# A change to a kernel

A Trainium2 kernel in Tile. Each change is traced through the code before it is run; then its result is given, and at the end why.

## The reference

~~~python
import jax, jax.numpy as jnp
from jax import lax
import numpy as np
D_MODEL = 1024
BATCH = 1
SEQ = 1024
DEPTH = 1
D_MIX = 2 * D_MODEL
CONV_W = D_MIX // 4
CONV_K = 31
RET_W = D_MIX // 4
RET_HEADS = 4
RET_HD = RET_W // RET_HEADS
RET_CHUNK = 128
MLA_W = D_MIX // 2
MLA_HEADS = 8
MLA_V_HD = MLA_W // MLA_HEADS
MLA_NOPE = 128
MLA_ROPE = 64
MLA_Q_RANK = 384
MLA_KV_RANK = 256
ATTN_BLOCK = 128
ROPE_BASE = 10000.0
EPS = 1e-6
OFF_RET = 2 * CONV_W
OFF_QLAT = OFF_RET + 3 * RET_W
OFF_KVLAT = OFF_QLAT + MLA_Q_RANK
OFF_KROPE = OFF_KVLAT + MLA_KV_RANK
OFF_GATE = OFF_KROPE + MLA_ROPE
N_IN = OFF_GATE + D_MIX
SPLIT_POINTS = (OFF_RET, OFF_QLAT, OFF_KVLAT, OFF_KROPE, OFF_GATE)
kernel_name = "hybrid_conv_retention_mla_encoder"
def rmsnorm(x, g):
    xf = x.astype(jnp.float32)
    y = xf * lax.rsqrt(jnp.mean(xf * xf, axis=-1, keepdims=True) + EPS)
    return (y * g.astype(jnp.float32)).astype(x.dtype)
def rope_tables(seq, dim, dtype):
    inv = 1.0 / (ROPE_BASE ** (jnp.arange(0, dim, 2, dtype=jnp.float32) / dim))
    ang = jnp.arange(seq, dtype=jnp.float32)[:, None] * inv[None, :]
    ang = jnp.concatenate([ang, ang], axis=-1)
    return jnp.cos(ang).astype(dtype), jnp.sin(ang).astype(dtype)
def apply_rope(x, cos, sin):
    x1, x2 = jnp.split(x, 2, axis=-1)
    return x * cos + jnp.concatenate([-x2, x1], axis=-1) * sin
def conv_module(u, dw_w, dw_b, ln_g, ln_b):
    a, b = jnp.split(u, 2, axis=-1)
    h = a * jax.nn.sigmoid(b)
    h = lax.conv_general_dilated(
        h, dw_w[:, None, :].astype(h.dtype), window_strides=(1,),
        padding=[(CONV_K // 2, CONV_K // 2)],
        dimension_numbers=('NWC', 'WIO', 'NWC'),
        feature_group_count=CONV_W) + dw_b.astype(h.dtype)
    hf = h.astype(jnp.float32)
    mu = jnp.mean(hf, axis=-1, keepdims=True)
    var = jnp.mean(jnp.square(hf - mu), axis=-1, keepdims=True)
    hn = (hf - mu) * lax.rsqrt(var + EPS) * ln_g.astype(jnp.float32) + ln_b.astype(jnp.float32)
    return jax.nn.silu(hn).astype(u.dtype)
def retention_scan(q, k, v, log_g, strict):
    B, H, S, D = q.shape
    C = RET_CHUNK
    N = S // C
    qc = q.reshape(B, H, N, C, D)
    kc = k.reshape(B, H, N, C, D)
    vc = v.reshape(B, H, N, C, D)
    idx = jnp.arange(C, dtype=jnp.float32)
    diff = idx[:, None] - idx[None, :]
    mask = (diff > 0) if strict else (diff >= 0)
    decay_in = jnp.where(mask[None], jnp.exp(log_g[:, None, None] * jnp.maximum(diff, 0.0)[None]), 0.0)
    s = jnp.einsum('bhnid,bhnjd->bhnij', qc, kc) * decay_in[None, :, None]
    inner = jnp.einsum('bhnij,bhnjd->bhnid', s, vc)
    k_dec = jnp.exp(log_g[:, None] * (C - 1 - idx)[None, :])
    kv = jnp.einsum('bhnjd,bhnje->nbhde', kc * k_dec[None, :, None, :, None], vc)
    chunk_dec = jnp.exp(log_g * C)[None, :, None, None]
    def step(state, kv_n):
        return chunk_dec * state + kv_n, state
    _, prev = lax.scan(step, jnp.zeros((B, H, D, D), q.dtype), kv)
    q_dec = jnp.exp(log_g[:, None] * (idx + 1.0)[None, :])
    cross = jnp.einsum('bhnid,nbhde->bhnie', qc * q_dec[None, :, None, :, None], prev)
    return (inner + cross).reshape(B, H, S, D)
def retention_branch(u_qkv, decay_logit, cos, sin):
    B, S, _ = u_qkv.shape
    q, k, v = jnp.split(u_qkv, 3, axis=-1)
    q = q.reshape(B, S, RET_HEADS, RET_HD)
    k = k.reshape(B, S, RET_HEADS, RET_HD)
    v = v.reshape(B, S, RET_HEADS, RET_HD)
    q = apply_rope(q, cos[:, None, :], sin[:, None, :])
    k = apply_rope(k, cos[:, None, :], sin[:, None, :]) * (RET_HD ** -0.5)
    q, k, v = [t.transpose(0, 2, 1, 3).astype(jnp.float32) for t in (q, k, v)]
    log_g = jax.nn.log_sigmoid(decay_logit.astype(jnp.float32))
    flip = lambda t: jnp.flip(t, axis=2)
    o = retention_scan(q, k, v, log_g[0], False) + flip(
        retention_scan(flip(q), flip(k), flip(v), log_g[1], True))
    mu = jnp.mean(o, axis=-1, keepdims=True)
    var = jnp.mean(jnp.square(o - mu), axis=-1, keepdims=True)
    o = (o - mu) * lax.rsqrt(var + EPS)
    return o.transpose(0, 2, 1, 3).reshape(B, S, RET_W).astype(u_qkv.dtype)
def mla_branch(q_lat, kv_lat, k_rope_raw, qa_g, w_uq, kva_g, w_ukv, cos, sin):
    B, S, _ = q_lat.shape
    q = (rmsnorm(q_lat, qa_g) @ w_uq).reshape(B, S, MLA_HEADS, MLA_NOPE + MLA_ROPE)
    q_nope = q[..., :MLA_NOPE]
    q_rope = apply_rope(q[..., MLA_NOPE:], cos[:, None, :], sin[:, None, :])
    kv = (rmsnorm(kv_lat, kva_g) @ w_ukv).reshape(B, S, MLA_HEADS, MLA_NOPE + MLA_V_HD)
    k_nope = kv[..., :MLA_NOPE]
    v = kv[..., MLA_NOPE:]
    k_rope = apply_rope(k_rope_raw, cos, sin)
    scale = (MLA_NOPE + MLA_ROPE) ** -0.5
    nb = S // ATTN_BLOCK
    def to_blocks(t):
        return t.reshape(B, nb, ATTN_BLOCK, *t.shape[2:]).swapaxes(0, 1)
    def attend(blk):
        qn, qr = blk
        s = (jnp.einsum('bqhd,bkhd->bhqk', qn, k_nope)
             + jnp.einsum('bqhr,bkr->bhqk', qr, k_rope))
        p = jax.nn.softmax(s.astype(jnp.float32) * scale, axis=-1).astype(v.dtype)
        return jnp.einsum('bhqk,bkhd->bqhd', p, v)
    o = lax.map(attend, (to_blocks(q_nope), to_blocks(q_rope)))
    return o.swapaxes(0, 1).reshape(B, S, MLA_W)
def setup_inputs(seed: int = 0) -> dict:
    key = jax.random.key(seed)
    ks = jax.random.split(key, 16)
    f32 = jnp.float32
    nrm = lambda k, shape, s: jax.random.normal(k, shape, f32) * s
    base_logit = jnp.log(2.0 ** (5.0 + jnp.arange(RET_HEADS, dtype=f32)) - 1.0)
    return {
        "x": nrm(ks[0], (BATCH, SEQ, D_MODEL), 1.0),
        "norm_g": 1.0 + nrm(ks[1], (DEPTH, D_MODEL), 0.02),
        "w_in": nrm(ks[2], (DEPTH, D_MODEL, N_IN), D_MODEL ** -0.5),
        "conv_dw_w": nrm(ks[3], (DEPTH, CONV_K, CONV_W), CONV_K ** -0.5),
        "conv_dw_b": nrm(ks[4], (DEPTH, CONV_W), 0.02),
        "conv_ln_g": 1.0 + nrm(ks[5], (DEPTH, CONV_W), 0.02),
        "conv_ln_b": nrm(ks[6], (DEPTH, CONV_W), 0.02),
        "ret_decay_logit": base_logit[None, None, :] + nrm(ks[7], (DEPTH, 2, RET_HEADS), 0.1),
        "mla_qa_g": 1.0 + nrm(ks[8], (DEPTH, MLA_Q_RANK), 0.02),
        "mla_w_uq": nrm(ks[9], (DEPTH, MLA_Q_RANK, MLA_HEADS * (MLA_NOPE + MLA_ROPE)), MLA_Q_RANK ** -0.5),
        "mla_kva_g": 1.0 + nrm(ks[10], (DEPTH, MLA_KV_RANK), 0.02),
        "mla_w_ukv": nrm(ks[11], (DEPTH, MLA_KV_RANK, MLA_HEADS * (MLA_NOPE + MLA_V_HD)), MLA_KV_RANK ** -0.5),
        "w_out": nrm(ks[12], (DEPTH, D_MIX, D_MODEL), D_MIX ** -0.5),
        "final_g": 1.0 + nrm(ks[13], (D_MODEL,), 0.02),
    }
def reference(x, norm_g, w_in, conv_dw_w, conv_dw_b, conv_ln_g, conv_ln_b, ret_decay_logit,
              mla_qa_g, mla_w_uq, mla_kva_g, mla_w_ukv, w_out, final_g):
    S = x.shape[1]
    cos_r, sin_r = rope_tables(S, RET_HD, x.dtype)
    cos_m, sin_m = rope_tables(S, MLA_ROPE, x.dtype)
    for l in range(DEPTH):
        h = rmsnorm(x, norm_g[l])
        u = h @ w_in[l]
        u_conv, u_ret, u_q, u_kv, u_kr, u_gate = jnp.split(u, SPLIT_POINTS, axis=-1)
        y_conv = conv_module(u_conv, conv_dw_w[l], conv_dw_b[l], conv_ln_g[l], conv_ln_b[l])
        y_ret = retention_branch(u_ret, ret_decay_logit[l], cos_r, sin_r)
        y_mla = mla_branch(u_q, u_kv, u_kr, mla_qa_g[l], mla_w_uq[l], mla_kva_g[l], mla_w_ukv[l], cos_m, sin_m)
        y = jnp.concatenate([y_conv, y_ret, y_mla], axis=-1) * jax.nn.silu(u_gate)
        x = x + y @ w_out[l]
    return rmsnorm(x, final_g)
_drawn_inputs = setup_inputs
def setup_inputs(seed=0):
    import zlib
    import numpy as np
    out = dict(_drawn_inputs(seed))
    spreads = {}
    factors = {'norm_g': 4.117,
     'conv_dw_b': 8.0,
     'conv_ln_g': 8.0,
     'conv_ln_b': 8.0,
     'mla_qa_g': 8.0,
     'mla_kva_g': 8.0,
     'final_g': 2.739}
    for name, (base, spread) in spreads.items():
        noise = np.random.default_rng([zlib.crc32(name.encode()), seed]).standard_normal(out[name].shape)
        drawn = base * np.exp(spread * noise) if base else spread * noise
        out[name] = __import__('jax').numpy.asarray(drawn.astype(out[name].dtype))
    for name, factor in factors.items():
        out[name] = (out[name] * factor).astype(out[name].dtype)
    return out
~~~

## The kernel

This version passes the check below. Parts that the changes do not touch are left out, as marked.

~~~python
from contextlib import ExitStack
import numpy as np
import concourse.bass as bass
import concourse.tile as tile
from concourse import bass_isa, mybir
F32 = mybir.dt.float32
F32R = mybir.dt.float32r
AF = mybir.ActivationFunctionType
ALU = mybir.AluOpType
AX = mybir.AxisListType
ADD, SUB, MUL, MAX = ALU.add, ALU.subtract, ALU.mult, ALU.max
P = 128
S = 1024
D = 1024
KT = D // P
HS = 512
CONV_K = 31
HALO = CONV_K // 2
NC_CONV = 4
RH = 4
C = 128
NCH = S // C
MH = 8
QT = 3
KVT = 2
NG = 16
EPS = 1e-6
KSCALE = 128.0 ** -0.5
SM_SCALE = 192.0 ** -0.5
UW = 256
NU = 21
VH_BUFS = 10
K_BUFS, Q_BUFS = 4, 2
P_BUFS, PT_BUFS = 3, 2
NWA = 5
NYA = 5
LTB = 3
PRO = ["up", "pp", "pp", "pv", "S", "S"]
MAIN2 = ["pp", "pp"]
BG2 = ["qk", "up", "qk", "up", "qk", "pv"]
T18, T19 = 8, 8
XN = [4, 1, 1, 1, 1, 1, 1, 1]
LASTC = [(0, 0, 256), (1, 0, HS), (0, 256, HS)]
W2_BUFS = 11
NWARM = 12
V_G, V_CW, V_CB, V_LG, V_LB, V_QG, V_KG = 0, 8, 132, 136, 140, 144, 147
NV = 149
def body(tc, xT, x, w_in, w_uqn, w_uqr, w_uk, w_uv, w_out, vecs, decay, final_g,
         t_ret, t_mla, t_idx, t_iota, idm, out):
    nc = tc.nc
    act, dve, pool, pe, sp = nc.scalar, nc.vector, nc.gpsimd, nc.tensor, nc.sync
    def stt(eng, o, a, s, b, op0, op1):
        eng.scalar_tensor_tensor(o, a, s, b, op0=op0, op1=op1)
    def tt(eng, o, a, b, op):
        eng.tensor_tensor(o, a, b, op=op)
    def split_l(eng, lo, src, hi, scale=1.0):
        stt(eng, lo, src, scale, hi.bitcast(F32), MUL, SUB)
    root = ExitStack()
    const = root.enter_context(tc.tile_pool(name="const", bufs=1, side="left"))
    psx = ExitStack()
    psp = [psx.enter_context(tc.tile_pool(name="psum", bufs=1, space=bass.MemoryType.PSUM))]
    PSB = {"qk": 3, "pp": 2, "pv": 1, "up": 2}
    cnt = [0]
    def ps(tag, w=HS):
        cnt[0] += 1
        return psp[0].tile([P, w], F32, name=f"ps{cnt[0]}", tag=tag, bufs=PSB[tag])
    MAIN = ["qk", "pp", "qk", "pp", "qk"]
    BG = ["up", "up", "pv"]
    rr = {"m": 0, "b": 0}
    def ps_main():
        rr["m"] += 1
        return ps(MAIN[rr["m"] % len(MAIN)])
    def ps_bg():
        rr["b"] += 1
        return ps(BG[rr["b"] % len(BG)])
    def mk(pl, shape, dt=F32, tag=None, bufs=None):
        cnt[0] += 1
        kw = {} if bufs is None else {"bufs": bufs}
        return pl.tile(shape, dt, name=f"{tag}{cnt[0]}", tag=tag, **kw)
    r_dram = tc.dram_tile([S], F32, name="r_dram")
    g_dram = [tc.dram_tile([P, S], F32, name=f"g_dram{i}") for i in range(NG)]
    y_dram = [tc.dram_tile([P, S], F32, name=f"y_dram{i}") for i in range(NG)]
    l_dram = [tc.dram_tile([P, S], F32, name=f"l_dram{i}") for i in range(QT + KVT + 1)]
    vec = mk(const, [P, 160], tag="vec")[:, :NV]
    rcol = mk(const, [P, KT], tag="rcol")
    eps_c = mk(const, [P, 8], tag="epsc")
    pool.memset(eps_c, -0.5)
    cwh = mk(const, [P, 144], tag="cwh")[:, :NC_CONV * CONV_K]
    ones = mk(const, [P, P], tag="ones")
    pool.memset(ones, 1.0)
    def rsqrt_col(o, a, scale, eps):
        pool.tensor_scalar(o, a, scale, eps, op0=MUL, op1=ADD)
        n = o.shape[-1]
        pool.tensor_tensor(o, o, eps_c[:, :n], op=ALU.pow)
    p1x = ExitStack()
    p1 = p1x.enter_context(tc.tile_pool(name="p1", bufs=1, side="left"))
    xH = [mk(p1, [P, S], F32R, tag=f"xH{k}") for k in range(KT)]
    xL = [mk(p1, [P, S], F32R, tag=f"xL{k}") for k in range(KT)]
    rbc = mk(p1, [P, S], tag="rbc")
    edge = mk(root.enter_context(tc.tile_pool(name="edge", bufs=1, side="right")), [P, 24], tag="edge")
    pool.memset(edge, 0.0)
    r0x = ExitStack()
    r0 = r0x.enter_context(tc.tile_pool(name="r0", bufs=1, side="right"))
    cvx = ExitStack()
    cv = cvx.enter_context(tc.tile_pool(name="cv", bufs=1, side="right"))
    ssx = mk(cv, [P, S], tag="cm")
    def load_x(k, n):
        tf = mk(cv, [P, S + 2 * HALO], tag="hp", bufs=4)[:, :S] if k < 4 else mk(cv, [P, S], tag="acc", bufs=4)
        g = vec[:, V_G + k:V_G + k + 1]
        for i in range(n):
            c = slice(i * S // n, (i + 1) * S // n)
            sp.dma_start(tf[:, c], xT[k * P:(k + 1) * P, c])
            if k == 0 and i == 0:
                pool.dma_start(vec, vecs)
                w0[0][2](0, 1)
            act.activation(xH[k][:, c], tf[:, c], AF.Identity, scale=g)
            split_l(dve, xL[k][:, c], tf[:, c], xH[k][:, c], g)
        xraw.append(tf)
    def sq_x(k):
        tf = xraw[k]
        if k == 0:
            act.activation(ssx, tf, AF.Square)
        else:
            act.activation(tf, tf, AF.Square)
            tt(dve, ssx, ssx, tf, ADD)
    xraw = []
    def load_w(u, g, steps=()):
        hi = mk(p1, [P, 4, UW], F32R, tag="wh", bufs=4)
        lo = mk(p1, [P, 4, UW], F32R, tag="wl", bufs=4)
        t = mk(p1, [P, 4, UW], tag="wraw", bufs=2)
        def piece(a, b):
            sp.dma_start(t[:, a:b], w_in[u, g, :, a:b])
            act.copy(hi[:, a:b], t[:, a:b])
            split_l(dve, lo[:, a:b], t[:, a:b], hi[:, a:b])
        if steps is None:
            return hi, lo, piece
        sp.dma_start(t, w_in[u, g])
        act.copy(hi, t)
        split_l(dve, lo, t, hi)
        return hi, lo
    def load_unit(u):
        pr = [load_w(u, 0), load_w(u, 1)]
        return [(pr[k // 4][0][:, k % 4, :], pr[k // 4][1][:, k % 4, :]) for k in range(KT)]
    def mm3(o, sh, sl, mh, ml, first, last, skip=False):
        pe.matmul(o, sh, mh, start=first, stop=False, skip_group_check=skip)
        pe.matmul(o, sh, ml, start=False, stop=False, skip_group_check=skip)
        pe.matmul(o, sl, mh, start=False, stop=last, skip_group_check=skip)
    a_half = {}
    def ev_conv(ci, hp):
        def ev(t, h, o):
            hs = slice(h * HS, (h + 1) * HS)
            if t == 0:
                a = mk(cv, [P, HS], tag="ca", bufs=4)
                dve.tensor_tensor(a, o, rbc[:, hs], op=MUL)
                a_half[ci, h] = a
            else:
                b = mk(cv, [P, HS], tag="cb", bufs=2)
                dve.tensor_tensor(b, o, rbc[:, hs], op=MUL)
                act.activation(b, b, AF.Tanh, scale=0.5)
                stt(dve, hp[:, HALO + h * HS:HALO + (h + 1) * HS], b, 1.0, a_half[ci, h], ADD, MUL)
        return ev
    def ev_gate(gi):
        def ev(t, h, o):
            hs = slice(h * HS, (h + 1) * HS)
            a = mk(p1, [P, HS], tag="ga", bufs=2)
            dve.tensor_tensor(a, o, rbc[:, hs], op=MUL)
            act.activation(a, a, AF.Silu)
            sp.dma_start(g_dram[gi + t][:, hs], a)
        return ev
    gpool = [p1, "ga", 2]
    def ev_gate_t(gi):
        def ev(t, h, o):
            hs = slice(h * HS, (h + 1) * HS)
            a = mk(gpool[0], [P, HS], tag=gpool[1], bufs=gpool[2])
            gpool[:] = gpool[3:] + gpool[:3]
            stt(dve, a, o, 0.5, rbc[:, hs], MUL, MUL)
            act.activation(o, a, AF.Tanh)
            stt(dve, a, o, 1.0, a, ADD, MUL)
            sp.dma_start(g_dram[gi + t][:, hs], a)
        return ev
    bg = []
    def tick(n):
        while n > 0 and bg:
            g = bg.pop(0)
            try:
                next(g)
                n -= 1
                if g in rrobin:
                    bg.append(g)
                else:
                    bg.insert(0, g)
            except StopIteration:
                pass
    rrobin = []
    def drain():
        tick(1 << 30)
    def run_unit(u, w, ev, nxt, per, hook=None):
        res = None
        for t in range(2):
# ... lines 200 to 220 left out
    oz = ps("pv")
# ... lines 222 to 232 left out
        wh, wl = w0[k // 4][0][:, k % 4, :], w0[k // 4][1][:, k % 4, :]
# ... lines 234 to 245 left out
    for i in range(NC_CONV):
# ... lines 247 to 250 left out
        accs.append(mk(cv, [P, S], tag="acc", bufs=4))
    def row_rsqrt(ss, scale, eps, o, d, col=None):
        if col is None:
            col = mk(const, [P, 16], tag="rrc", bufs=2)[:, :KT]
# ... lines 255 to 275 left out
    act.activation(e1, e1, AF.Exp, scale=-1.0)
# ... lines 277 to 280 left out
    NT = 9
# ... lines 282 to 291 left out
    def conv_gen(ci):
        hp, acc = hps[ci], accs[ci]
        wv = cwh[:, ci * CONV_K:(ci + 1) * CONV_K]
        dve.tensor_scalar(acc, hp[:, 0:S], wv[:, 0:1], vec[:, V_CB + ci:V_CB + ci + 1], op0=MUL, op1=ADD)
        yield
        for j in range(1, CONV_K):
            stt(dve, acc, hp[:, j:j + S], wv[:, j:j + 1], acc, MUL, ADD)
            yield
        if ci > 0:
            tt(dve, cm, accs[0] if ci == 1 else cm, acc, ADD)
            yield
# ... lines 303 to 367 left out
    for ss, n, d in ((lss, 384.0, lq_dram), (lsk, 256.0, lk_dram)):
        row_rsqrt(ss, 1.0 / n, EPS, None, d)
    def trig(pl, tag):
        c, s_ = mk(pl, [P, S], tag=tag, bufs=2), mk(pl, [P, S], tag=tag, bufs=2)
        sp.dma_start(c, t_ret[0])
        sp.dma_start(s_, t_ret[1])
        tt(pool, c, c, rbc, MUL)
        tt(pool, s_, s_, rbc, MUL)
        return c, s_
    def ev_rope(dst, tr, tmp):
        cosr, sinr = tr
        def ev(t, h, o):
            hs = slice(h * HS, (h + 1) * HS)
            a, b = tmp()
            dve.tensor_tensor(a, o, cosr[:, hs], op=MUL)
            dve.tensor_tensor(b[0:64], o[64:128], sinr[64:128, hs], op=MUL)
            dve.tensor_tensor(b[64:128], o[0:64], sinr[0:64, hs], op=MUL)
            tt(pool, dst[:, t, hs], a, b, ADD)
        return ev
    def run_v(u, w, nxt, vN, per):
        res = None
        for sp2 in range(4):
# ... lines 390 to 418 left out
    rt = rtx.enter_context(tc.tile_pool(name="rt", bufs=1, reuse_waits="tile", side="right"))
# ... lines 420 to 422 left out
    def w2():
        return mk(rt, [P, HS], tag="w2", bufs=W2_BUFS)
    big = {"n": 0, "tile": None, "t": 0}
    def w2r(h):
        if h < 2:
            return mk(rt, [P, HS], F32R, tag="w2", bufs=W2_BUFS)
        i = big["n"] % 4
        big["n"] += 1
        if i == 0:
            big["t"] = (big["t"] + 1) % 3
            big["tile"] = mk(r0, [P, 2, S], F32R, tag=("v0", "k0", "q0")[big["t"]])
        return big["tile"][:, i // 2, i % 2 * HS:(i % 2 + 1) * HS]
# ... lines 435 to 442 left out
    act.activation(gC, lg, AF.Exp, scale=float(C))
# ... lines 444 to 459 left out
        for hf in range(2):
# ... lines 461 to 494 left out
        for hf in range(2):
# ... lines 496 to 557 left out
    def hook():
        drain()
        rtx.close()
        r0x.close()
        fin = root.enter_context(tc.tile_pool(name="fin", bufs=1, reuse_waits="tile", side="right"))
        la = latx.enter_context(tc.tile_pool(name="la", bufs=1, reuse_waits="tile", side="right"))
        wt = wtx.enter_context(tc.tile_pool(name="wt", bufs=1, reuse_waits="tile", side="right"))
        late.extend([fin, la, wt])
        lx = lxx.enter_context(tc.tile_pool(name="lx", bufs=1, reuse_waits="tile", side="right"))
        late.append(lx)
        gpool[:] = [wt, "xr", 1, wt, "xs", 1]
    late, latx, wtx, lxx = [], ExitStack(), ExitStack(), ExitStack()
    wn = run_unit(20, wn, ev_gate_t(14), 21, 14, hook)
    fin, la, wt, lx = late
# ... lines 572 to 575 left out
    def wload(src, n, w, tag):
        r = mk(wt, [P, HS], tag="wr", bufs=2)[:, :n * w].rearrange("p (n w) -> p n w", n=n)
        hi = mk(wt, [P, n, w], F32R, tag="wh" + tag)
        lo = mk(wt, [P, n, w], F32R, tag="wl" + tag)
        sp.dma_start(r, src)
        act.copy(hi, r)
        split_l(dve, lo, r, hi)
        return hi, lo
    def lw_k(h):
        return wload(w_uk[h], KVT, P, "k")
    def lw_q(h):
        return wload(w_uqn[h], QT, P, "q")
    def lw_r(p):
        return wload(w_uqr[p], QT, P, "r")
    def lw_v(p):
        return wload(w_uv[p], KVT, 256, "v")
    def half(i):
        return slice(i * HS, (i + 1) * HS)
    def row_bc(pl, tag, d, h):
        t = mk(pl, [P, HS], tag=tag)
        sp.dma_start(t, d[half(h)].rearrange("(o s) -> o s", o=1).to_broadcast([P, HS]))
        return t
    krt, rows = [], {}
    def lat_rows(h):
        rows[1, h] = row_bc(fin, "rb", lk_dram, h)
        rows[0, h] = row_bc(wt, "xh", lq_dram, h)
    def lat(i, h):
        pl, tag, n = LT.pop(0)
        LT.append((pl, tag, n))
        t = mk(pl, [P, HS], tag=tag, bufs=n)
        sp.dma_start(t, l_dram[i][:, half(h)])
        g = vec[:, V_QG + i:V_QG + i + 1]
        tt(dve, t, t, rows[int(i >= QT), h], MUL)
        act.activation(lH[i][:, half(h)], t, AF.Identity, scale=g)
        split_l(dve, lL[i][:, half(h)], t, lH[i][:, half(h)], g)
    LT = [(lx, "lt", LTB)] * LTB + [(fin, "osb", 2), (fin, "g", 2)] * 2
# ... lines 612 to 614 left out
    W = {("k", 0): lw_k(0)}
# ... lines 616 to 630 left out
    psp[0] = root.enter_context(tc.tile_pool(name="psa", bufs=1, space=bass.MemoryType.PSUM, reuse_waits="tile"))
# ... lines 632 to 634 left out
    at = atx.enter_context(tc.tile_pool(name="at", bufs=1, reuse_waits="tile", side="left"))
# ... lines 636 to 638 left out
    PRO_ = list(PRO)
    def sc(tag, bufs, dt=F32):
        return mk(at, [P, HS], dt, tag=tag, bufs=bufs)
    def g_kr():
        for h in range(2):
            o = ps_up()
            pe.matmul(o, i2, krt[h], start=True, stop=True)
            act.copy(K2[0:64, half(h)], o[0:64])
            act.copy(K3[64:128, half(h)], o[64:128])
            split_l(dve, K2[64:128, half(h)], o[64:128], K3[64:128, half(h)])
            split_l(dve, K3[0:64, half(h)], o[0:64], K2[0:64, half(h)])
    def ps_up():
        tag = PRO_.pop(0) if PRO_ else "up"
        return ps(tag, 2 * HS)[:, :HS] if tag == "S" else ps(tag)
    def up3(w, lat, n, hf):
        o = ps_up()
        for k in range(n):
            mm3(o, w[0][:, k, :], w[1][:, k, :], lH[lat + k][:, half(hf)], lL[lat + k][:, half(hf)], k == 0, k == n - 1)
        return o
    def g_k(h, hf):
        o = up3(W["k", h], QT, KVT, hf)
        hi, lo = sc("kH", K_BUFS, F32R), sc("kL", K_BUFS, F32R)
        act.copy(hi, o)
        split_l(dve, lo, o, hi)
        kk[h, hf] = hi, lo
    def g_q(h, hf):
        o = up3(W["q", h], 0, QT, hf)
        hi, lo = sc("qH", Q_BUFS, F32R), sc("qL", Q_BUFS, F32R)
        act.activation(hi, o, AF.Identity, scale=SM_SCALE)
        split_l(dve, lo, o, hi, SM_SCALE)
        qq[h, hf] = hi, lo
    rst = {}
    def g_r(p, hf):
        o = up3(W["r", p], 0, QT, hf)
        xr = mk(wt, [P, HS], tag="xr")
        xs = mk(wt, [P, HS], tag="xs")
        act.copy(xr, o)
        for q in range(4):
            s0 = (q ^ 1) * 32
            sp.dma_start(xs[q * 32:(q + 1) * 32], xr[s0:s0 + 32])
        rst[p, hf] = xr, xs
    def g_r2(p, hf):
        xr, xs = rst.pop((p, hf))
        tt(pool, xr, xr, cosm[:, half(hf)], MUL)
        tt(pool, xs, xs, sinm[:, half(hf)], MUL)
        tt(pool, xr, xr, xs, ADD)
        xh = mk(wt, [P, HS], F32R, tag="xh")
        act.copy(xh, xr)
        a, b = sc("QA", 3, F32R), sc("QB", 3, F32R)
        split_l(dve, a[0:64], xr[0:64], xh[0:64])
        split_l(dve, b[0:64], xr[64:128], xh[64:128])
        act.copy(a[64:128], xh[0:64].bitcast(F32))
        act.copy(b[64:128], xh[64:128].bitcast(F32))
        q2[2 * p, hf], q2[2 * p + 1, hf] = a, b
    def g_v(p, i):
        wh, wl = W["v", p]
        o = ps_up()
        for j in range(2):
            st = 2 * i + j
            for k in range(KVT):
                ss = slice(st * P, (st + 1) * P)
                mm3(o[:, j * 256:(j + 1) * 256], lH[QT + k][:, ss], lL[QT + k][:, ss], wh[:, k, :], wl[:, k, :],
                    k == 0, k == KVT - 1)
        for j in range(2):
            kt = 2 * i + j
            oj = o[:, j * 256:(j + 1) * 256]
            hi = mk(at, [P, 256], F32R, tag="vH", bufs=VH_BUFS)
            lo = mk(at, [P, 256], F32R, tag="vL", bufs=VH_BUFS)
            act.copy(hi, oj)
            split_l(dve, lo, oj, hi)
            vv[p, kt] = hi, lo
    class Unit:
        def __init__(self, u):
            self.h, self.qh = u // 2, u % 2
            self.rs = mk(at, [P, 32], tag="rs", bufs=2)[:, :4]
            self.p = []
            self.PT = [None, None]
        def qk(self, i):
            t, j = i // 2, i % 2
            if j == 0:
                self.S = ps("S", 2 * HS)
            kh, kl = kk[self.h, j]
            qh, ql = qq[self.h, self.qh]
            Q2 = q2[self.h, self.qh]
            ts = slice(t * P, (t + 1) * P)
            o = self.S[:, half(j)]
            pe.matmul(o, qh[:, ts], kh, start=True, stop=False)
            pe.matmul(o, qh[:, ts], kl, start=False, stop=False)
            pe.matmul(o, ql[:, ts], kh, start=False, stop=False)
            pe.matmul(o, Q2[:, ts], K2[:, half(j)], start=False, stop=False)
            pe.matmul(o, Q2[:, ts], K3[:, half(j)], start=False, stop=True)
            if j == 1:
                nm = mk(at, [P, 8], tag="nm", bufs=4)[:, :1]
                dve.tensor_reduce(nm, self.S, axis=AX.X, op=MAX, negate=True)
                p = mk(at, [P, S], tag="P", bufs=P_BUFS)
                act.activation(p, self.S, AF.Exp, bias=nm, accum_out=self.rs[:, t:t + 1])
                self.p.append(p)
        def tr(self, t, j):
            if t == 0:
                self.PT[j] = [mk(at, [P, 4, HS], F32R, tag=g, bufs=PT_BUFS) for g in ("PH", "PL")]
            ph, pl = (v[:, :, t * P:(t + 1) * P] for v in self.PT[j])
            o = ps("pp")
            for c in range(4):
                pe.transpose(o[:, c * P:(c + 1) * P], self.p[t][:, (4 * j + c) * P:(4 * j + c + 1) * P], ident)
            o = o.rearrange("p (c q) -> p c q", c=4)
            act.copy(ph, o)
            split_l(dve, pl, o, ph)
        def norm(self):
            i = self.h * 2 + self.qh
            self.g = mk(fin, [P, HS], tag="g", bufs=2)
            sp.dma_start(self.g, g_dram[8 + self.h][:, half(self.qh)])
            dve.reciprocal(self.rs, self.rs)
            d = tc.dram_tile([HS], F32, name=f"rs_dram{i}")
            c = ps("pp")
            pe.transpose(c[:4, :P], self.rs, ident)
            row = mk(at, [4, P], tag="rr", bufs=2)
            act.copy(row, c[:4, :P])
            sp.dma_start(d.rearrange("(t p) -> t p", p=P), row)
            rb = mk(fin, [P, HS], tag="rb", bufs=1)
            sp.dma_start(rb, d.rearrange("(o s) -> o s", o=1).to_broadcast([P, HS]))
            tt(pool, self.g, self.g, rb, MUL)
        def pvs(self, j):
            if j == 0:
                self.pv = ps("pv")
            p, c = self.h // 2, (self.h % 2) * P
            ph, pl = self.PT[j]
            for i in range(4):
                vh, vl = vv[p, 4 * j + i]
                mm3(self.pv, vh[:, c:c + P], vl[:, c:c + P], ph[:, i], pl[:, i], j + i == 0, j + i == 4)
        def fin(self):
            o = mk(fin, [P, HS], tag="osb", bufs=2)
            tt(dve, o, self.pv, self.g, MUL)
            sp.dma_start(y_dram[8 + self.h][:, half(self.qh)], o)
    g_k(0, 0)
    g_r(0, 0)
    lat_rows(1)
    lat(3, 1)
    lat(4, 1)
    g_kr()
    g_q(0, 0)
    g_v(0, 0)
    g_r2(0, 0)
    g_k(0, 1)
    for i in range(QT):
        lat(i, 1)
    g_r(0, 1)
    g_r2(0, 1)
    lxx.close()
    sxx = ExitStack()
    def slot_plan(u):
        p, r = u // 4, u % 4
        a, b = 2 * p, 2 * p + 1
        last = p == MH // 2 - 1
        if r == 0:
            return {0: [lambda: W.update({("k", b): lw_k(b)}), lambda: g_q(a, 1)],
                    4: [lambda: g_v(p, 1)], 5: [lambda: g_v(p, 2)],
                    6: [lambda: W.update({("q", b): lw_q(b)})],
                    7: [lambda: g_v(p, 3)]}
        if r == 1:
            d = {0: [lambda: g_k(b, 0)], 1: [lambda: g_k(b, 1)], 4: [lambda: g_q(b, 0)]}
            if not last:
                d[2] = [lambda: W.update({("r", p + 1): lw_r(p + 1)})]
                d[6] = [lambda: g_r(p + 1, 0)]
                d[7] = [lambda: W.update({("v", p + 1): lw_v(p + 1)})]
            return d
        if r == 2:
            d = {0: [lambda: g_q(b, 1)]}
            if not last:
                d[1] = [lambda: g_r2(p + 1, 0), lambda: W.update({("k", a + 2): lw_k(a + 2)})]
                d[4] = [lambda: g_k(a + 2, 0)]
                d[5] = [lambda: W.update({("q", a + 2): lw_q(a + 2)})]
                d[6] = [lambda: g_k(a + 2, 1)]
            return d
        if last:
            return {}
        return {0: [lambda: g_r(p + 1, 1)], 1: [lambda: g_v(p + 1, 0)], 4: [lambda: g_q(a + 2, 0)],
                5: [lambda: g_r2(p + 1, 1)]}
    fg_y = {}
    NUN = 2 * MH
    prev = None
    for u in range(NUN):
        cur = Unit(u)
        plan = slot_plan(u)
        if u == NUN - 1:
            sxx.close()
            wtx.close()
            latx.close()
            pax = ExitStack()
            pa = pax.enter_context(tc.tile_pool(name="pa", bufs=1, reuse_waits="tile", side="right"))
            woH = [mk(pa, [P, D], F32R, tag=f"woH{k}") for k in range(NWA)]
            woL = [mk(pa, [P, D], F32R, tag=f"woL{k}") for k in range(NWA)]
            rp = [pa, 1, 1]
            def wo_load(k):
                t = mk(rp[0], [P, D], tag="wor", bufs=rp[1])
                sp.dma_start(t, w_out[k * P:(k + 1) * P, :])
                act.copy(woH[k], t)
                split_l(dve, woL[k], t, woH[k])
            def y_load(hf, k):
                if rp[0] is not pa and k % 2:
                    t = mk(fin, [P, HS], tag="g", bufs=2)
                else:
                    t = mk(rp[0], [P, HS], tag="yr", bufs=rp[2])
                pool_ = pa if k % 8 < NYA else rp[0]
                hi = mk(pool_, [P, HS], F32R, tag=f"yh{k % 8}")
                lo = mk(pool_, [P, HS], F32R, tag=f"yl{k % 8}")
                sp.dma_start(t, y_dram[k][:, half(hf)])
                act.copy(hi, t)
                split_l(dve, lo, t, hi)
                fg_y[hf, k] = hi, lo
            plan = {1 + k: [lambda k=k: wo_load(k), lambda k=k: y_load(0, k)] for k in range(NWA)}
        for i in range(8):
            cur.qk(i)
            t, j = (i // 2 - 1) % 4, i % 2
            if i < 2:
                if prev:
                    prev.tr(t, j)
                    if j == 1:
                        prev.norm()
            else:
                if prev and i in (2, 3):
                    prev.pvs(j)
                cur.tr(t, j)
                if prev and i == 3:
                    prev.fin()
            for f in plan.get(i, []):
                f()
        prev = cur
    SB = [("S",), ("S",), ("pp", "pp"), ("pv", "up")]
    def bank_pair(i):
        if i < 2:
            o = ps("S", 2 * HS)
            return [o[:, half(c)] for c in range(2)]
        return [ps(a) for a in SB[i]]
    prev.tr(3, 0)
    prev.tr(3, 1)
    prev.norm()
    ob = [bank_pair(i) for i in range(2)]
    def wo_mm(st, k, c, a=0, b=HS):
        yh, yl = fg_y[st // 4, k]
        ss = slice((st % 4) * P, (st % 4 + 1) * P)
        cs = slice(c * HS + a, c * HS + b)
        mm3(ob[st % 4][c][:, a:b], yh[:, ss], yl[:, ss], woH[k][:, cs], woL[k][:, cs], k == 0, k == NG - 1, st == 7)
    for k in range(NWA):
        for st in range(2):
            for c in range(2):
                wo_mm(st, k, c)
    prev.pvs(0)
    prev.pvs(1)
    prev.fin()
    atx.close()
    pb = root.enter_context(tc.tile_pool(name="pb", bufs=1, reuse_waits="tile", side="left"))
    rp[:] = [pb, 2, 2]
    woH += [mk(pb, [P, D], F32R, tag=f"woH{k}") for k in range(NWA, NG)]
    woL += [mk(pb, [P, D], F32R, tag=f"woL{k}") for k in range(NWA, NG)]
    fg = mk(pb, [P, D], tag="fg")
    for k in range(NWA, 8):
        wo_load(k)
        y_load(0, k)
    ob += [bank_pair(i) for i in range(2, 4)]
    for k in range(NWA):
        for st in range(2, 4):
            for c in range(2):
                wo_mm(st, k, c)
    for k in range(NWA, 8):
        for st in range(4):
            for c in range(2):
                wo_mm(st, k, c)
        wo_load(k + 3)
        y_load(0, k + 3)
    for k in range(11, NG):
        wo_load(k)
        y_load(0, k)
    sp.dma_start(fg, final_g.to_broadcast([P, D]))
    def finish(st):
        z = mk(pb, [P, D], tag="z", bufs=2)
        sp.dma_start(z, x[st * P:(st + 1) * P, :])
        s2 = mk(pb, [P, 4], tag="s2", bufs=2)
        s1 = mk(pb, [P, 2], tag="s1", bufs=2)
        o2 = ob[st % 4]
        ch = [(0, 0, HS), (1, 0, HS)] if st < 7 else LASTC
        for i, (c, a, b) in enumerate(ch):
            for k in range(8, NG):
                wo_mm(st, k, c, a, b)
            zc = z[:, c * HS + a:c * HS + b]
            tt(dve, zc, o2[c][:, a:b], zc, ADD)
            sq = mk(fin, [P, HS], tag="osb", bufs=2)[:, :b - a]
            act.activation(sq, zc, AF.Square, accum_out=s2[:, i:i + 1])
            zf = o2[c][:, a:b] if st == 7 else zc
            tt(dve, zf, zc, fg[:, c * HS + a:c * HS + b], MUL)
            if 0 < i < len(ch) - 1:
                tt(pool, s2[:, i:i + 1], s2[:, i - 1:i], s2[:, i:i + 1], ADD)
            if i == len(ch) - 2:
                pool.tensor_scalar(s1[:, 0:1], s2[:, i:i + 1], 1.0 / D, EPS, op0=MUL, op1=ADD)
        i = len(ch) - 1
        stt(dve, s1[:, 1:2], s2[:, i:i + 1], 1.0 / D, s1[:, 0:1], MUL, ADD)
        pool.tensor_tensor(s1[:, 1:2], s1[:, 1:2], eps_c[:, :1], op=ALU.pow)
        for c in range(2):
            zf = o2[c] if st == 7 else z[:, half(c)]
            if c == 0:
                act.activation(z[:, half(c)], zf, AF.Identity, scale=s1[:, 1:2])
            else:
                dve.tensor_scalar(z[:, half(c)], zf, s1[:, 1:2], None, op0=MUL)
            sp.dma_start(out[st * P:(st + 1) * P, half(c)], z[:, half(c)])
    for st in range(4):
        finish(st)
    for k in range(8):
        y_load(1, k)
    for st in range(4, 8):
        ob[st % 4] = bank_pair(st % 4)
        for c in range(2):
            for k in range(8):
                wo_mm(st, k, c)
        if st == 7:
            for k in range(8, NG):
                y_load(1, k)
    for st in range(4, 8):
        finish(st)
    pax.close()
    root.close()
def _tables():
    f = np.float32
    pos = np.arange(S, dtype=f)
    def cs(dim):
        inv = (f(1.0) / (f(10000.0) ** (np.arange(0, dim, 2, dtype=f) / f(dim)))).astype(f)
        ang = (pos[:, None] * inv[None, :]).astype(f)
        ang = np.concatenate([ang, ang], axis=-1)
        return np.cos(ang).astype(f), np.sin(ang).astype(f)
    c, s = cs(128)
    sgn = np.where(np.arange(128) < 64, 1.0, -1.0).astype(f)
    t_ret = np.stack([c.T, (s * sgn).T])
    c, s = cs(64)
    sg = np.where(np.arange(64) < 32, -1.0, 1.0).astype(f)
    ss = s * sg
    t_mla = np.stack([np.concatenate([c, c], 1).T * f(SM_SCALE), np.concatenate([ss, ss], 1).T * f(SM_SCALE),
                      np.concatenate([c, ss], 1).T])
    i = np.arange(128, dtype=f)
    t_idx = np.stack([np.maximum(i[None, :] - i[:, None], 0), np.maximum(i[:, None] - i[None, :], 0)], axis=1)
    t_iota = np.zeros((128, 2, 128), f)
    t_iota[:, 0, :] = i[None, :] + 1
    t_iota[:, 1, 0] = i
    t_iota[:, 1, 1] = 127 - i
    eye = np.eye(128, dtype=f)
    e2 = np.tile(np.eye(64, dtype=f), (2, 2))
    idm = np.stack([eye, e2])
    return [np.ascontiguousarray(a.astype(f)) for a in (t_ret, t_mla, t_idx, t_iota, idm)]
def _cols():
    r = lambda a, n: list(range(a, a + n))
    cols = []
    for t in range(4):
# ... lines 988 to 997 left out
def layout(inputs):
    a = {k: np.asarray(v) for k, v in inputs.items()}
    x = a["x"][0]
    def pt(v):
        return np.ascontiguousarray(v.reshape(-1, 128).T)
    def kp(v, w):
        return v.reshape(-1, P, v.shape[1] // w, w).transpose(2, 1, 0, 3)
# ... lines 1005 to 1011 left out
    res = dict(
        xT=x.T, x=x, w_in=a["w_in"][0][:, _cols()].reshape(2, 4, P, NU, UW).transpose(3, 0, 2, 1, 4),
        w_uqn=kp(uq[:, :, :128].reshape(384, 1024), P), w_uqr=kp(uq[:, :, 128:].reshape(384, 512), P),
        w_uk=kp(ukv[:, :, :128].reshape(256, 1024), P), w_uv=kp(ukv[:, :, 128:].reshape(256, 1024), 256),
        w_out=a["w_out"][0], vecs=vecs, decay=a["ret_decay_logit"][0].reshape(1, 8),
        final_g=a["final_g"].reshape(1, 1024),
        t_ret=t_ret, t_mla=t_mla, t_idx=t_idx, t_iota=t_iota, idm=idm)
    return {k: np.ascontiguousarray(v) for k, v in res.items()}
def kernel(**inputs):
    import concourse.bacc as _bacc
    from concourse.bass_utils import run_bass_kernel_spmd as _run
    arrays = layout(inputs)
    nc = _bacc.Bacc("TRN2", target_bir_lowering=False, num_devices=1)
    feeds, args = {}, {}
    for name, v in arrays.items():
        feeds[f"in_{name}_dram"] = v
        args[name] = nc.dram_tensor(f"in_{name}_dram", v.shape, mybir.dt.from_np(v.dtype), kind="ExternalInput").ap()
    o = nc.dram_tensor("out_0_dram", (S, D), F32, kind="ExternalOutput").ap()
    with tile.TileContext(nc, schedule_with_timeline_sim=True) as tc:
        body(tc, out=o, **args)
    r = _run(nc, [feeds], core_ids=[0])
    return r.results[0]["out_0_dram"].reshape(1, S, D)
~~~

## The check

Each version is built for the chip and then run in the instruction-level simulator with its race detector on. The run must end, and the outputs must be finite and agree with the reference within bounds. A version can fail by a data race, a semaphore race, a deadlock, NaN or inf, wrong values, a read of memory that it has not written, or a refusal by the build. The simulator fills memory that was never written with NaN and refuses most reads of bytes that still belong to an earlier tile. Tile gives a tile its slot at its first write; tiles of one tag take their slots in the order in which the code first writes them, while other ready work may be reordered; a deadlock over slots is found when the kernel is built.

## Change 1, to the kernel above

~~~diff
--- before.py
+++ after.py
@@ -32,15 +32,12 @@
 VH_BUFS = 10
 K_BUFS, Q_BUFS = 4, 2
 P_BUFS, PT_BUFS = 3, 2
-NWA = 5
-NYA = 5
 LTB = 3
 PRO = ["up", "pp", "pp", "pv", "S", "S"]
 MAIN2 = ["pp", "pp"]
 BG2 = ["qk", "up", "qk", "up", "qk", "pv"]
 T18, T19 = 8, 8
 XN = [4, 1, 1, 1, 1, 1, 1, 1]
-LASTC = [(0, 0, 256), (1, 0, HS), (0, 256, HS)]
 W2_BUFS = 11
 NWARM = 12
 V_G, V_CW, V_CB, V_LG, V_LB, V_QG, V_KG = 0, 8, 132, 136, 140, 144, 147
@@ -81,6 +78,8 @@
     g_dram = [tc.dram_tile([P, S], F32, name=f"g_dram{i}") for i in range(NG)]
     y_dram = [tc.dram_tile([P, S], F32, name=f"y_dram{i}") for i in range(NG)]
     l_dram = [tc.dram_tile([P, S], F32, name=f"l_dram{i}") for i in range(QT + KVT + 1)]
+    wt_dram = [tc.dram_tile([P, D], F32, name=f"wt_dram{i}") for i in range(16)]
+    yc_dram = [tc.dram_tile([P, HS], F32, name=f"yc_dram{i}") for i in range(32)]
     vec = mk(const, [P, 160], tag="vec")[:, :NV]
     rcol = mk(const, [P, KT], tag="rcol")
     eps_c = mk(const, [P, 8], tag="epsc")
@@ -785,6 +784,32 @@
     g_r2(0, 1)
     lxx.close()
     sxx = ExitStack()
+    sx = sxx.enter_context(tc.tile_pool(name="sx", bufs=1, reuse_waits="tile", side="right"))
+    def w_comb(k):
+        a, b = mk(sx, [P, D], tag="sc", bufs=3), mk(sx, [P, D], tag="sc", bufs=3)
+        for r, t in ((k, a), (k + 8, b)):
+            for n in range(2):
+                sp.dma_start(t[:, half(n)], w_out[r * P:(r + 1) * P, half(n)])
+        b11, b12, b21, b22 = a[:, half(0)], a[:, half(1)], b[:, half(0)], b[:, half(1)]
+        tt(pool, b11, b12, b11, SUB)
+        tt(pool, b12, b22, b12, SUB)
+        tt(pool, b22, b22, b11, SUB)
+        tt(pool, b21, b21, b22, SUB)
+        for i, t in enumerate((a, b)):
+            for n in range(2):
+                sp.dma_start(wt_dram[2 * k + i][:, half(n)], t[:, half(n)])
+    def y_comb(k, a, b):
+        a11, a21, a12, a22 = a[:, half(0)], a[:, half(1)], b[:, half(0)], b[:, half(1)]
+        for t, r, hf in ((a11, k, 0), (a21, k, 1), (a12, k + 8, 0), (a22, k + 8, 1)):
+            sp.dma_start(t, y_dram[r][:, half(hf)])
+        tt(pool, a22, a21, a22, ADD)
+        tt(pool, a21, a11, a21, SUB)
+        tt(pool, a11, a22, a11, SUB)
+        tt(pool, a12, a12, a11, SUB)
+        for i, t in enumerate((a22, a11, a21, a12)):
+            sp.dma_start(yc_dram[4 * k + i], t)
+    def y_bg(k):
+        y_comb(k, mk(sx, [P, D], tag="sc", bufs=3), mk(sx, [P, D], tag="sc", bufs=3))
     def slot_plan(u):
         p, r = u // 4, u % 4
         a, b = 2 * p, 2 * p + 1
@@ -813,7 +838,6 @@
             return {}
         return {0: [lambda: g_r(p + 1, 1)], 1: [lambda: g_v(p + 1, 0)], 4: [lambda: g_q(a + 2, 0)],
                 5: [lambda: g_r2(p + 1, 1)]}
-    fg_y = {}
     NUN = 2 * MH
     prev = None
     for u in range(NUN):
@@ -825,27 +849,37 @@
             latx.close()
             pax = ExitStack()
             pa = pax.enter_context(tc.tile_pool(name="pa", bufs=1, reuse_waits="tile", side="right"))
-            woH = [mk(pa, [P, D], F32R, tag=f"woH{k}") for k in range(NWA)]
-            woL = [mk(pa, [P, D], F32R, tag=f"woL{k}") for k in range(NWA)]
-            rp = [pa, 1, 1]
-            def wo_load(k):
-                t = mk(rp[0], [P, D], tag="wor", bufs=rp[1])
-                sp.dma_start(t, w_out[k * P:(k + 1) * P, :])
-                act.copy(woH[k], t)
-                split_l(dve, woL[k], t, woH[k])
-            def y_load(hf, k):
-                if rp[0] is not pa and k % 2:
-                    t = mk(fin, [P, HS], tag="g", bufs=2)
-                else:
-                    t = mk(rp[0], [P, HS], tag="yr", bufs=rp[2])
-                pool_ = pa if k % 8 < NYA else rp[0]
-                hi = mk(pool_, [P, HS], F32R, tag=f"yh{k % 8}")
-                lo = mk(pool_, [P, HS], F32R, tag=f"yl{k % 8}")
-                sp.dma_start(t, y_dram[k][:, half(hf)])
+            grp = [pa]
+            def operand(src_, k, g, tag):
+                t = mk(grp[-1], [P, HS], tag="raw", bufs=3)
+                hi = mk(grp[g], [P, HS], F32R, tag=f"{tag}h{k}")
+                lo = mk(grp[g], [P, HS], F32R, tag=f"{tag}l{k}")
+                sp.dma_start(t, src_)
                 act.copy(hi, t)
                 split_l(dve, lo, t, hi)
-                fg_y[hf, k] = hi, lo
-            plan = {1 + k: [lambda k=k: wo_load(k), lambda k=k: y_load(0, k)] for k in range(NWA)}
+                return hi, lo
+            def wo(k, n):
+                return w_out[k * P:(k + 1) * P, half(n)]
+            def yo(k, hf):
+                return y_dram[k][:, half(hf)]
+            def wc(k, i):
+                return wt_dram[2 * k + i // 2][:, half(i % 2)]
+            def yc(k, i):
+                return yc_dram[4 * k + i]
+            SRC = {1: lambda k: (yo(k, 0), wo(k, 0)), 7: lambda k: (yc(k, 2), wc(k, 1)),
+                   2: lambda k: (yo(k + 8, 0), wo(k + 8, 0)), 6: lambda k: (yc(k, 1), wc(k, 3)),
+                   4: lambda k: (yo(k + 8, 1), wc(k, 2)), 5: lambda k: (yc(k, 0), wc(k, 0)),
+                   3: lambda k: (yc(k, 3), wo(k + 8, 1))}
+            GRP = {1: 0, 7: 1, 2: 0, 6: 1, 4: 0, 5: 1, 3: 0}
+            opd = {}
+            def pload(p, k):
+                ya, wb = SRC[p](k)
+                opd[p, k] = operand(ya, k, GRP[p], "oy"), operand(wb, k, GRP[p], "ow")
+            plan = {i: [lambda i=i: pload(1, i)] for i in range(8)}
+        if u >= 1 and u <= 8:
+            plan.setdefault(3, []).append(lambda k=u - 1: w_comb(k))
+        if u >= 2 and u % 2 == 0 and u <= 14:
+            plan.setdefault(6, []).append(lambda k=u // 2 - 1: y_bg(k))
         for i in range(8):
             cur.qk(i)
             t, j = (i // 2 - 1) % 4, i % 2
@@ -863,96 +897,109 @@
             for f in plan.get(i, []):
                 f()
         prev = cur
-    SB = [("S",), ("S",), ("pp", "pp"), ("pv", "up")]
-    def bank_pair(i):
-        if i < 2:
-            o = ps("S", 2 * HS)
-            return [o[:, half(c)] for c in range(2)]
-        return [ps(a) for a in SB[i]]
     prev.tr(3, 0)
     prev.tr(3, 1)
     prev.norm()
-    ob = [bank_pair(i) for i in range(2)]
-    def wo_mm(st, k, c, a=0, b=HS):
-        yh, yl = fg_y[st // 4, k]
-        ss = slice((st % 4) * P, (st % 4 + 1) * P)
-        cs = slice(c * HS + a, c * HS + b)
-        mm3(ob[st % 4][c][:, a:b], yh[:, ss], yl[:, ss], woH[k][:, cs], woL[k][:, cs], k == 0, k == NG - 1, st == 7)
-    for k in range(NWA):
+    setb = [o[:, half(c)] for o in (ps("S", 2 * HS), ps("S", 2 * HS)) for c in range(2)]
+    def prod(bank, p, k, st, first, last, a=0, b=HS):
+        (yh, yl), (wh, wl) = opd[p, k]
+        ss = slice(st * P, (st + 1) * P)
+        mm3(bank[st][:, a:b], yh[:, ss], yl[:, ss], wh[:, a:b], wl[:, a:b], first, last, True)
+    for k in range(6):
         for st in range(2):
-            for c in range(2):
-                wo_mm(st, k, c)
+            prod(setb, 1, k, st, k == 0, False)
     prev.pvs(0)
     prev.pvs(1)
     prev.fin()
     atx.close()
     pb = root.enter_context(tc.tile_pool(name="pb", bufs=1, reuse_waits="tile", side="left"))
-    rp[:] = [pb, 2, 2]
-    woH += [mk(pb, [P, D], F32R, tag=f"woH{k}") for k in range(NWA, NG)]
-    woL += [mk(pb, [P, D], F32R, tag=f"woL{k}") for k in range(NWA, NG)]
+    grp += [pb, pb]
+    z = [mk(pb, [P, D], tag=f"z{st}") for st in range(8)]
+    p1s = [mk(pb, [P, HS], tag=f"pr1{st}") for st in range(4)]
+    p7s = [mk(pb, [P, HS], tag=f"pr7{st}") for st in range(4)]
     fg = mk(pb, [P, D], tag="fg")
-    for k in range(NWA, 8):
-        wo_load(k)
-        y_load(0, k)
-    ob += [bank_pair(i) for i in range(2, 4)]
-    for k in range(NWA):
+    for k in range(8):
+        pload(7, k)
+    seta = [ps(t) for t in ("pp", "pp", "pv", "up")]
+    for k in range(6):
         for st in range(2, 4):
-            for c in range(2):
-                wo_mm(st, k, c)
-    for k in range(NWA, 8):
+            prod(setb, 1, k, st, k == 0, False)
+    for k in range(6, 8):
         for st in range(4):
-            for c in range(2):
-                wo_mm(st, k, c)
-        wo_load(k + 3)
-        y_load(0, k + 3)
-    for k in range(11, NG):
-        wo_load(k)
-        y_load(0, k)
+            prod(setb, 1, k, st, False, k == 7)
+    y_comb(7, z[6], z[7])
+    for st in range(4):
+        act.copy(p1s[st], setb[st])
+    def product(bank, p, nxt, fresh):
+        for k in range(8):
+            for st in range(4):
+                prod(bank, p, k, st, fresh and k == 0, k == 7)
+            if nxt is not None:
+                pload(nxt, k)
+    s2 = [mk(pb, [P, 4], tag=f"s2{st}") for st in range(8)]
+    s1 = [mk(pb, [P, 2], tag=f"s1{st}") for st in range(8)]
+    for k in range(8):
+        pload(2, k)
+    product(seta, 7, 6, True)
+    for st in range(4):
+        act.copy(p7s[st], seta[st])
+    for st in range(4):
+        sp.dma_start(z[st], x[st * P:(st + 1) * P, :])
     sp.dma_start(fg, final_g.to_broadcast([P, D]))
-    def finish(st):
-        z = mk(pb, [P, D], tag="z", bufs=2)
-        sp.dma_start(z, x[st * P:(st + 1) * P, :])
-        s2 = mk(pb, [P, 4], tag="s2", bufs=2)
-        s1 = mk(pb, [P, 2], tag="s1", bufs=2)
-        o2 = ob[st % 4]
-        ch = [(0, 0, HS), (1, 0, HS)] if st < 7 else LASTC
-        for i, (c, a, b) in enumerate(ch):
-            for k in range(8, NG):
-                wo_mm(st, k, c, a, b)
-            zc = z[:, c * HS + a:c * HS + b]
-            tt(dve, zc, o2[c][:, a:b], zc, ADD)
-            sq = mk(fin, [P, HS], tag="osb", bufs=2)[:, :b - a]
-            act.activation(sq, zc, AF.Square, accum_out=s2[:, i:i + 1])
-            zf = o2[c][:, a:b] if st == 7 else zc
-            tt(dve, zf, zc, fg[:, c * HS + a:c * HS + b], MUL)
-            if 0 < i < len(ch) - 1:
-                tt(pool, s2[:, i:i + 1], s2[:, i - 1:i], s2[:, i:i + 1], ADD)
-            if i == len(ch) - 2:
-                pool.tensor_scalar(s1[:, 0:1], s2[:, i:i + 1], 1.0 / D, EPS, op0=MUL, op1=ADD)
-        i = len(ch) - 1
-        stt(dve, s1[:, 1:2], s2[:, i:i + 1], 1.0 / D, s1[:, 0:1], MUL, ADD)
-        pool.tensor_tensor(s1[:, 1:2], s1[:, 1:2], eps_c[:, :1], op=ALU.pow)
+    for st in range(4):
+        tt(pool, p7s[st], p7s[st], p1s[st], ADD)
+    product(setb, 2, 4, False)
+    for st in range(4, 8):
+        sp.dma_start(z[st], x[st * P:(st + 1) * P, :])
+    def part(st, c, bank, i, a=0, b=HS):
+        zc = z[st][:, c * HS + a:c * HS + b]
+        tt(dve, zc, bank[:, a:b], zc, ADD)
+        sq = mk(fin, [P, HS], tag="osb", bufs=2)[:, :b - a]
+        act.activation(sq, zc, AF.Square, accum_out=s2[st][:, i:i + 1])
+        zf = bank[:, a:b] if st == 3 and c == 1 else zc
+        tt(dve, zf, zc, fg[:, c * HS + a:c * HS + b], MUL)
+    def close(st, n):
+        for i in range(1, n - 1):
+            tt(pool, s2[st][:, i:i + 1], s2[st][:, i - 1:i], s2[st][:, i:i + 1], ADD)
+        pool.tensor_scalar(s1[st][:, 0:1], s2[st][:, n - 2:n - 1], 1.0 / D, EPS, op0=MUL, op1=ADD)
+    def store(st, n, bank=None):
+        stt(dve, s1[st][:, 1:2], s2[st][:, n - 1:n], 1.0 / D, s1[st][:, 0:1], MUL, ADD)
+        pool.tensor_tensor(s1[st][:, 1:2], s1[st][:, 1:2], eps_c[:, :1], op=ALU.pow)
         for c in range(2):
-            zf = o2[c] if st == 7 else z[:, half(c)]
+            zf = bank if bank is not None and c == 1 else z[st][:, half(c)]
             if c == 0:
-                act.activation(z[:, half(c)], zf, AF.Identity, scale=s1[:, 1:2])
+                act.activation(z[st][:, half(c)], zf, AF.Identity, scale=s1[st][:, 1:2])
             else:
-                dve.tensor_scalar(z[:, half(c)], zf, s1[:, 1:2], None, op0=MUL)
-            sp.dma_start(out[st * P:(st + 1) * P, half(c)], z[:, half(c)])
+                dve.tensor_scalar(z[st][:, half(c)], zf, s1[st][:, 1:2], None, op0=MUL)
+            sp.dma_start(out[st * P:(st + 1) * P, half(c)], z[st][:, half(c)])
     for st in range(4):
-        finish(st)
-    for k in range(8):
-        y_load(1, k)
-    for st in range(4, 8):
-        ob[st % 4] = bank_pair(st % 4)
+        part(st, 0, setb[st], 0)
+    for st in range(4):
         for c in range(2):
+            tt(pool, z[4 + st][:, half(c)], z[4 + st][:, half(c)], p7s[st], ADD)
+        tt(pool, z[st][:, half(1)], z[st][:, half(1)], p1s[st], ADD)
+    product(seta, 6, 5, True)
+    for st in range(4):
+        zc = z[4 + st][:, half(0)]
+        tt(dve, zc, seta[st], zc, ADD)
+    product(setb, 4, 3, True)
+    for st in range(4):
+        part(4 + st, 0, setb[st], 0)
+        close(4 + st, 2)
+    product(seta, 5, None, False)
+    for st in range(4):
+        part(4 + st, 1, seta[st], 1)
+        store(4 + st, 2)
+    for st in range(4):
+        ch = [(0, HS)] if st < 3 else [(0, 256), (256, HS)]
+        n = 1 + len(ch)
+        for i, (a, b) in enumerate(ch):
             for k in range(8):
-                wo_mm(st, k, c)
-        if st == 7:
-            for k in range(8, NG):
-                y_load(1, k)
-    for st in range(4, 8):
-        finish(st)
+                prod(seta, 3, k, st, False, k == 7, a, b)
+            part(st, 1, seta[st], 1 + i, a, b)
+            if i == n - 3 or n == 2:
+                close(st, n)
+        store(st, n, seta[st] if st == 3 else None)
     pax.close()
     root.close()
 def _tables():
~~~

### Trace

1. The hunks, in order.
 - Constants `NWA`, `NYA`, `LASTC` go.
 - `wt_dram` (16 of [P, D]) and `yc_dram` (32 of [P, HS]) are added in DRAM.
 - Pool `sx` (tag `sc`, 3 slots of 4 KiB) opens on the right; `w_comb`, `y_comb`, `y_bg` are defined; `fg_y` goes.
 - At u == 15, `wo_load`/`y_load` give way to `operand`, `SRC`, `GRP`, `pload`. Tags `oyh/oyl/owh/owl{k}` and `raw` (3 slots) live in `pa`, later also in `pb`. `w_comb` is planned at i = 3 for u = 1..8, and `y_bg` at i = 6 for even u = 2..14.
 - `bank_pair`, `ob` and `finish` give way to `setb` (two `S` tiles, four banks), `seta` (`pp`, `pp`, `pv`, `up`), `prod`, `product`, `part`, `close`, `store`, with `z`, `p1s`, `p7s`, `s1`, `s2` in `pb`.

2. Algebra of `w_comb`. In order: b11 = B12-B11 = T1, b12 = B22-B12 = T3, b22 = B22-T1 = T2, b21 = B21-T2 = -T4. The stores give wc(k,0)=T1, wc(k,1)=T3, wc(k,2)=-T4, wc(k,3)=T2. `y_comb` forms a22 = A21+A22 = S1, a21 = A11-A21 = S3, a11 = S1-A11 = S2, a12 = A12-S2 = S4. The store order (a22, a11, a21, a12) gives yc 0..3 = S1, S2, S3, S4. `SRC` pairs 7: S3·T3, 6: S2·T2, 5: S1·T1, 4: A22·(-T4), 3: S4·B22, 1: A11·B11, 2: A12·B21. These are Winograd's seven products, with the sign of product 4 folded in.

3. Algebra of the outputs. `setb` holds P1, is copied to `p1s`, then `product(setb, 2, 4, False)` adds P2: C11. `p7s` becomes P7+P1. z[4+st] gets P1+P7 in both halves, and z[st] half 1 gets P1. `seta` restarts with P6, which is added to z[4+st] half 0; `setb` restarts with -P4, added there too: C21. `seta` then takes P5 on top of P6: C22 with the P1+P7 already in z. P3 on top gives P6+P5+P3, and with P1 in z it is C12. The sums agree.

4. Does accumulation without `start` hold across products? After `act.copy(p1s[st], setb[st])`, P2 starts with start=False. The Trainium skill's PSUM page says ScalarE and VectorE accesses neither set nor clear the written bits, so the bits P1 set still stand and P2 adds. In `seta`, P5 after P6 and P3 after P5 follow the same line; `fresh` is True exactly for 7, 6 and 4. For st = 3 the P3 columns are split at 256. `part` with st == 3, c == 1 writes `bank[:, 0:256]` while the remaining matmuls touch only 256:512, so no value is overwritten.

5. Operands for engines. The new `pool` instructions take only SBUF tiles: `a`, `b`, `p7s`, `p1s`, `z`, `s1`, `s2`, `eps_c`. PSUM is read only by `act` and `dve`, at most one PSUM tensor input each: in `part`, `bank` with `zc`. In `store`, the st = 3 bank goes through `dve.tensor_scalar`. Both `p7s` and `p1s` are filled by `act.copy` first. All legal.

6. Space. `pb`: operands 32 x 2 KiB = 65536 B, raw 6144, z 32768, p1s and p7s 16384, fg 4096, small columns about 512: 125440 B. `pa`: 65536 + 6144 = 71680 B. Formerly `pa` was 40960 + 4096 + 2048 + 20480 = 67584 B, and `pb` was 90112 + 8192 + 4096 + 12288 + 4096 + 8192 plus small columns, about 127000 B. The growth is about 2.5 KiB. Placement of K2, K3 and the tables is in omitted lines, so the total cannot be formed.

7. Slots of `sc`. w_comb(0) takes two of three slots; w_comb(1) at u = 2, i = 3 takes the third and then w_comb(0)'s first, whose last reader is a store traced earlier. y_bg(0) follows at i = 6 in the same way. First writes go a then b, each waiting only on earlier work. `sxx.close()` comes before `wtx` and `latx`, the reverse of opening. No cycle arises.

8. Operand slots. pload(2, k) rewrites the `pa` tags of product 1 after all product 1 matmuls are traced. In `product`, `pload(nxt, k)` follows step k's matmuls: `product(seta, 7, 6, True)` at k = 0, 3, 7 rewrites `pb` tags only after their use, and group 0/1 alternation (7→6→5 in `pb`, 2→4→3 in `pa`) is consistent.

9. Who writes `wt_dram` before its reads? w_comb(k) at u = k+1 covers k = 0..7 by u = 8; the first read is at pload(7, 0), after unit 15. Closed by `if u >= 1 and u <= 8`.

10. Who writes `yc_dram`? y_bg(k) at u = 2k+2, i = 6 reads `y_dram[k]` and `y_dram[k+8]`. Head k's second half is stored by `prev.fin()` at i = 3 of that same unit, so for k = 0 (u = 2) and k = 6 (u = 14) the sources exist. The condition `u <= 14` ends at k = 6, so y_bg(7) never runs. Entries 28..31 depend on `y_comb(7, z[6], z[7])` alone.

11. Where does that call stand against the first read of entries 28..31? The order after `atx.close()` is: `z` allocated; `for k in range(8): pload(7, k)`; `seta`; the product 1 loops; then `y_comb(7, z[6], z[7])`. At k = 7, `SRC[7]` evaluates `yc(k, 2)` = `yc_dram[4 * 7 + 2]` = `yc_dram[30]`, and `operand` issues `sp.dma_start(t, src_)` immediately. Is there another writer of `yc_dram[30]`? y_comb(6) writes 24..27, and nothing else names 30. Dependencies follow the traced order, so the later store becomes a write after this read and must wait for it; rescheduling cannot put it first.

12. What the read does: it brings 2 KiB per partition of never-written DRAM into `raw`, then `act.copy` and `split_l` carry it into `oyh7`/`oyl7`. The k = 7 matmuls of P7 use it, `p7s` takes it, and it enters z[4..7], i.e. output rows 512..1023. The later reads of entries 29, 28 and 31 (products 6, 5, 3) come after the call and are sound.

13. Remaining places. z[6] and z[7] as scratch are refilled with `x` only after `y_comb`'s stores are traced. `close(4+st, 2)` has an empty loop and reads s2 column 0, written by `part`. For st = 3, n = 3: close runs at i = 0 when column 1 exists, and store reads column 2. Both are in order.

14. Weighing. The algebra, banks and slots close. The read of `yc_dram[30]` before its only write holds on every schedule and is met first. The forecast is a read of memory never written; NaN in the output would be its consequence.

Verdict before the run: it reads memory that it has not written, or goes out of bounds (chance of passing: 4 in 100).

### Result

The version produced NaN or inf.

~~~text
NonfiniteError: yc_dram30_148 has 65536 nan elements, 100%
~~~

## Trying a fix

Step 11 found it: `yc_dram[30]` is loaded by `pload(7, 7)` before `y_comb(7, z[6], z[7])` stores it. The message's 65536 NaN elements are the whole [128, 512] tile. The repair must trace that call after `z` exists and before the `pload(7, k)` loop.

~~~diff
--- before.py
+++ after.py
@@ -919,4 +919,5 @@
     p7s = [mk(pb, [P, HS], tag=f"pr7{st}") for st in range(4)]
     fg = mk(pb, [P, D], tag="fg")
+    y_comb(7, z[6], z[7])
     for k in range(8):
         pload(7, k)
@@ -928,5 +929,4 @@
         for st in range(4):
             prod(setb, 1, k, st, False, k == 7)
-    y_comb(7, z[6], z[7])
     for st in range(4):
         act.copy(p1s[st], setb[st])
~~~

The sources in `y_dram[7]` and `y_dram[15]` are traced before `atx.close()`, so all four stores now precede every read of entries 28 to 31. No tile is added; `z[6]` and `z[7]` are only written earlier, over space whose last uses are already traced, and no wait circle appears. The remaining risk is a hidden fault after the seven products, such as their combined rounding against the bounds. The algebra and slot order recount cleanly, so passing is likely. Chance of passing: 86 in 100.

The patched version passed the check.

The pass confirms the cause, and the patch cures it with no part of the change given up. Try 1's "The repair must trace that call after `z` exists and before the `pload(7, k)` loop" asks too much: only `pload(7, 7)` in that loop reads an entry that the call writes, so the loads for k = 0..6 needlessly follow the call in traced order. The patched version was not run on a chip.

## Why change 1 failed

The rule that decides the case is that Tile takes dependencies from traced order, so it does not make a load traced before the only store of its bytes wait for that store. This rests on the code and on the check's NaN fill.

Before the change no combined tile existed: `y_load` read `y_dram`, and `prev.fin()` stores the last half of `y_dram[15]` before the loads that need it.

A chip would be harmed too (not run): P7 would take whatever bytes the DRAM held in its k = 7 term, and `p7s` carries P7 into `z[4]` to `z[7]`, output rows 512 to 1023.

The trace in hindsight. The cause and the exact tile were forecast right, but the kind of failure was not: the run was stopped as non-finite. Steps 10 and 11 decided it and hold. Step 14 is wrong in the kind it names, "The forecast is a read of memory never written": the run ended as non-finite, and the message reports the NaN in the DRAM tile itself. Step 6 leaves out the 12288 bytes of `sc`, rested on left-out lines and formed no total. The patched version keeps the products, banks and slots of the trace, so its pass supports those closures in the simulator.

To carry over. When a loop of background work covers all but the last index and one late call covers the rest, find the first load of that last index and check that it is traced after the call. If fresh DRAM tiles of a float dtype such as F32 are loaded before any store, expect the simulator's NaN fill to be what is reported.
